# A change to a kernel

A Trainium2 kernel in raw Bass for eight cores. Each change is traced through the code before it is run; then its result is given, and at the end why.

## The inputs

From the reference program:

~~~python
D_MODEL = 2048
BATCH = 2
SEQ = 4096
DEPTH = 1
HEAD_DIM = 128
N_HEADS_DIL = 8
D_DIL = N_HEADS_DIL * HEAD_DIM
DIL_PATTERNS = ((128, 1), (512, 4), (2048, 16))
BLOCK = 128
N_GROUPS_SG = 4
SG_CHUNK = 128
SG_GROUP_DIM = 128
D_SG = N_GROUPS_SG * SG_GROUP_DIM
N_HEADS_MEM = 4
D_MEM_ATTN = N_HEADS_MEM * HEAD_DIM
N_MEM = 256
D_MIX = D_DIL + D_SG + D_MEM_ATTN
D_IN_PROJ = 3 * D_DIL + 2 * D_SG + D_MEM_ATTN
N_BUCKETS = 32
MAX_DISTANCE = 2048
D_FF = -(-(8 * D_MODEL) // (3 * 256)) * 256
DEEPNORM_ALPHA = (2 * DEPTH) ** 0.25
DEEPNORM_BETA = (8 * DEPTH) ** -0.25
LN_EPS = 1e-5
kernel_name = "hybrid_dilated_sgmlp_memxattn_deepnorm_block"
def setup_inputs(seed: int = 0) -> dict:
    key = jax.random.key(seed)
    ks = jax.random.split(key, 20)
    n = jax.random.normal
    f32 = jnp.float32
    return {
        "x": n(ks[0], (BATCH, SEQ, D_MODEL), f32),
        "mem": n(ks[1], (BATCH, N_MEM, D_MODEL), f32),
        "w_in": n(ks[2], (DEPTH, D_MODEL, D_IN_PROJ), f32) * D_MODEL ** -0.5,
        "rel_bias": n(ks[3], (N_BUCKETS, N_HEADS_DIL), f32) * 0.5,
        "sg_ln_g": 1.0 + 0.02 * n(ks[4], (DEPTH, D_SG), f32),
        "sg_ln_b": 0.02 * n(ks[5], (DEPTH, D_SG), f32),
        "w_spatial": n(ks[6], (DEPTH, N_GROUPS_SG, SG_CHUNK, SG_CHUNK), f32) * SG_CHUNK ** -0.5,
        "b_spatial": 1.0 + 0.02 * n(ks[7], (DEPTH, N_GROUPS_SG, SG_CHUNK), f32),
        "w_mem_kv": n(ks[8], (DEPTH, D_MODEL, 2 * D_MEM_ATTN), f32) * D_MODEL ** -0.5,
        "w_out": n(ks[9], (DEPTH, D_MIX, D_MODEL), f32) * (D_MIX ** -0.5 * DEEPNORM_BETA),
        "ln1_g": 1.0 + 0.02 * n(ks[10], (DEPTH, D_MODEL), f32),
        "ln1_b": 0.02 * n(ks[11], (DEPTH, D_MODEL), f32),
        "w_gate": n(ks[12], (DEPTH, D_MODEL, D_FF), f32) * D_MODEL ** -0.5,
        "w_up": n(ks[13], (DEPTH, D_MODEL, D_FF), f32) * D_MODEL ** -0.5,
        "w_down": n(ks[14], (DEPTH, D_FF, D_MODEL), f32) * (D_FF ** -0.5 * DEEPNORM_BETA),
        "ln2_g": 1.0 + 0.02 * n(ks[15], (DEPTH, D_MODEL), f32),
        "ln2_b": 0.02 * n(ks[16], (DEPTH, D_MODEL), f32),
    }
~~~

## The kernel

This version passes the check below. Parts that the changes do not touch are left out, as marked.

~~~python
import contextlib
import math
import numpy as np
import concourse.bass as bass
import concourse.mybir as mybir
from concourse.bass_utils import run_bass_kernel_spmd
F32 = mybir.dt.float32
BF16 = mybir.dt.bfloat16
AF = mybir.ActivationFunctionType
ALU = mybir.AluOpType
K = 1024
NF = 44
ALPHA = float(2.0 ** 0.25)
SCALE = float(128.0 ** -0.5)
LN_EPS = 1e-5
TZROW = 128 * 385 + 128
SBUF_BASE = 16512
GROW = 384
VOWN, VR1H, VR4H, V16A = 0, 1, 2, 3
NVST = 12
KS = [range(0, 1), range(1, 2)] + [range(2 * i, 2 * i + 2) for i in range(1, 8)]
KA = list(range(8, 16)) + list(range(7))
KB = KA + [7]
MEM_OF = {0: [0, 1], 1: [2], 2: [3], 3: [4], 4: [5], 5: [6], 6: [7], 7: []}
GU_ORDER = [(0, 0), (1, 0), (0, 1), (1, 1)] + [(f, tb) for f in range(2, NF) for tb in range(2)]
OWN_T = list(range(16, 24))
HALO_T = list(range(15, -1, -1))
V_ORDER = [(p, t) for p in range(4) for t in OWN_T] + [(p, t) for p in range(4) for t in HALO_T]
V_SEQ = {pt: n for n, pt in enumerate(V_ORDER)}
def head_units(h):
    units = [("r1", i) for i in range(4)] + [("r4", i) for i in range(4)] + [("r16", i) for i in range(4)]
    for j, i in enumerate(MEM_OF[h]):
        units.insert(6 + 4 * j, ("mem", i))
    return units
def feed_plan(sizes, n):
    left, pos, plan = sum(sizes), 0, []
    ends = [sum(sizes[:g + 1]) for g in range(len(sizes))]
    for i in range(n):
        q = -(-left // (2 * (n - i)))
        slots = []
        for _ in range(2):
            m = min(q, left)
            slots.append((m, [g for g, e in enumerate(ends) if pos < e <= pos + m]))
            pos, left = pos + m, left - m
        plan.append(slots)
    return plan
# ... lines 47 to 66 left out
def cols(t, start, step, n):
    return t[:, start:start + step * (n - 1) + 1:step]
def build_program():
    nc = bass.Bass("TRN2", target_bir_lowering=False)
    def din(name, shape):
        return nc.dram_tensor(name, shape, F32, kind="ExternalInput")
# ... lines 73 to 97 left out
    d_out = nc.dram_tensor("out", [1024, 2048], F32, kind="ExternalOutput")
    d_g = nc.dram_tensor("gtab", [1, 24 * GROW], F32)
    d_tz = nc.dram_tensor("tz", [1, 24 * TZROW], F32)
    d_vd = nc.dram_tensor("vd", [4, 3072 * 256], BF16)
    d_x1 = nc.dram_tensor("x1d", [1024, 2048], F32)
    def bcast_rows(handle, n):
        return bass.AP(handle, 0, [[0, 128], [1, n]])
    def piece(handle, i):
        return handle.ap()[i].rearrange("p (k c) -> p k c", c=256)
    def A(name, shape, dt, off):
        return nc.alloc_sbuf_tensor_at(name, shape, dt, offset=SBUF_BASE + int(off))
# ... lines 109 to 113 left out
    def headset(b, off):
        return dict(QT=A(f"QT{b}", [128, 1024], BF16, off), Q16=A(f"QS{b}", [128, 16, 64], BF16, off + 2 * K),
                    KN=A(f"KN{b}", [128, 1536], BF16, off + 4 * K), KH=A(f"KH{b}", [128, 16, 128], BF16, off + 7 * K),
                    KO=A(f"KO{b}", [128, 16, 64], BF16, off + 11 * K))
# ... lines 118 to 153 left out
    woc = [A(f"woc{c}", [128, 16, 512], BF16, 16 * c * K) for c in range(4)]
    x1T = A("x1T", [128, 16, 1024], BF16, 64 * K)
    xc0 = A("xc0", [128, 8, 512], F32, 128 * K)
    xr_off = [160 * K, 166 * K, 172 * K]
    xr = [A(f"xr{i}", [128, 1536], F32, xr_off[i]) for i in range(3)]
    ln1b = A("ln1b", [128, 2048], F32, 144 * K)
    xb = [A("xb0", [128, 2048], BF16, 152 * K), A("xb1", [128, 2048], BF16, 156 * K)]
    stats_c = A("stats_c", [128, 8, 4, 6], F32, 204 * K)
    mv_c = A("mv_c", [128, 8, 4], F32, 204 * K + 768)
    ln1g = A("ln1g", [128, 2048], F32, 196 * K)
    gu = [A("gu0", [128, 16, 256], BF16, 188 * K), A("gu1", [128, 16, 256], BF16, 180 * K),
          A("gu2", [128, 16, 256], BF16, 172 * K)]
    hTa = A("hTa", [128, 32, 1024], BF16, 0)
    hTb = A("hTb", [128, 12, 1024], BF16, 96 * K)
    sgt = [A("sgt0", [128, 512], F32, 196 * K), A("sgt1", [128, 512], F32, 198 * K)]
    wdb = [A("wdA", [128, NF, 256], BF16, 128 * K), A("wdB", [128, NF, 256], BF16, 150 * K)]
    Y0 = A("Y0", [128, 8, 256], F32, 120 * K)
    Y1 = A("Y1", [128, 4, 8, 256], F32, 64 * K)
    Y5 = A("Y5", [128, 3, 8, 256], F32, 172 * K)
    ln2g = A("ln2g", [128, 2048], F32, 128 * K)
    ln2b = A("ln2b", [128, 2048], F32, 136 * K)
    stats_d = A("stats_d", [128, 8, 8, 6], F32, 200 * K)
    mv_d = A("mv_d", [128, 8, 4], F32, 202 * K)
    def hT_ap(f, cs):
        return hTa[:, f, cs] if f < 32 else hTb[:, f - 32, cs]
    def Yt(c):
        return Y0[:, :, :] if c == 0 else Y1[:, c - 1, :, :] if c < 5 else Y5[:, c - 5, :, :]
    def xtile(k, t):
        if t < 16:
            return xTh[:, t // 4, k, (t % 4) * 128:(t % 4 + 1) * 128]
        return xTo[:, k, (t - 16) * 128:(t - 15) * 128]
    st_of, pt_of, st_prev, pt_prev = unit_buffers()
    qk_plan = {h: feed_plan([16] * 8, len(head_units(h))) for h in range(7)}
    wo_plan = feed_plan([15] * 8, 12)
    def qk_names(h):
        own = [("q", h, 0), ("q", h, 1), ("ko", h, 0), ("ko", h, 1)]
        halo = [("kh", h, 3), ("kh", h, 2), ("kh", h, 1), ("kh", h, 0)]
        return halo + own if h == 7 else own + halo
    def by_dve(name):
        if name[0] == "v":
            return V_SEQ[name[1:]] % 2 == 0
        if name[0] == "km":
            return name[1] % 2 == 0
        if name[0] == "vm":
            return name[2] % 2 == 0
        return name[0] in ("ko", "kh") and name[2] in ((0,) if name[0] == "ko" else (3, 1))
    with contextlib.ExitStack() as st:
        psf = [st.enter_context(nc.psum_tensor(f"psf{i}", [128, 512], F32)) for i in range(8)]
        def sem(name):
            return st.enter_context(nc.semaphore(name))
        full = [sem(f"full{b}") for b in range(8)]
        free = [sem(f"free{b}") for b in range(8)]
        p0_in = [sem(f"p0_in{s}") for s in range(9)]
        ring_in = [sem(f"ring_in{i}") for i in range(4)]
        xth_in = [sem(f"xth_in{i}") for i in range(4)]
        c0_in, c1_in, ln1g_in, ln1b_in, ln2_in = sem("c0_in"), sem("c1_in"), sem("ln1g_in"), sem("ln1b_in"), sem("ln2_in")
        mem_in, kvs_in = sem("mem_in"), [sem("kvs_in0"), sem("kvs_in1")]
        g_out, tz_out = sem("g_out"), sem("tz_out")
        vst_out = [sem(f"vst_out{i}") for i in range(NVST)]
        v1_in, v4_in, v16_in = sem("v1_in"), sem("v4_in"), sem("v16_in")
        t1_in, t4_in, t16_in = sem("t1_in"), sem("t4_in"), sem("t16_in")
        wo_in = [sem(f"wo_in{c}") for c in range(4)]
        xc0_in, xr_in = sem("xc0_in"), [sem(f"xr_in{i}") for i in range(3)]
        x1_out = [sem(f"x1_out{t}") for t in range(8)]
        gu_in, wd_in = [sem(f"gu_in{i}") for i in range(3)], [sem("wd_in0"), sem("wd_in1")]
        y_in, out_done = [sem(f"y_in{c}") for c in range(8)], sem("out_done")
        consts = sem("consts")
        sg_var, sg_std, vln_ready, mixed = sem("sg_var"), sem("sg_std"), sem("vln_ready"), sem("mixed")
        t16o_set = sem("t16o_set")
        p_ready = [sem(f"p_ready{i}") for i in range(4)]
        rdm_ready, rden, normed = sem("rdm_ready"), sem("rden"), sem("normed")
        ln1_var, ln1_std, x1_piece, xb_piece = sem("ln1_var"), sem("ln1_std"), sem("x1_piece"), sem("xb_piece")
        ln2_var, ln2_std, y_piece = sem("ln2_var"), sem("ln2_std"), sem("y_piece")
        dve_step, act_step = sem("dve_step"), sem("act_step")
        PS = {}
        def bank(name):
            return psf[PS[name][0]]
        def wait_full(e, name):
            e.wait_ge(full[PS[name][0]], PS[name][1])
        def wait_free(e, name):
            e.wait_ge(free[PS[name][0]], PS[name][1])
        p_nth, p_n = {}, [0] * 4
        for h in range(8):
            for u in head_units(h):
# ... lines 238 to 241 left out
        with nc.Block() as block:
            @block.tensor
            def _(e):
                def begin(name):
                    n = len(PS)
                    PS[name] = (n % 8, n // 8 + 1)
                    if n >= 8:
                        e.wait_ge(free[n % 8], n // 8)
                    return psf[n % 8]
                GT = [(g, tb) for g in range(4) for tb in range(2)]
                for g, tb in GT:
                    begin(("u", g, tb))
                for s in range(9):
# ... lines 255 to 260 left out
                    else:
                        for g, tb in GT:
# ... lines 263 to 265 left out
                            ins.then_inc(full[PS["u", g, tb][0]], 1)
                def group(name, lhs, rhs, width=512, n=16):
                    ps = begin(name)
                    for k in range(n):
                        ins = e.matmul(ps[:, 0:width], lhsT=lhs(k), rhs=rhs(k), start=(k == 0), stop=(k == n - 1))
                    ins.then_inc(full[PS[name][0]], 1)
# ... lines 272 to 281 left out
                def v_group(p, t):
                    group(("v", p, t), lambda k: xtile(k, t), lambda k: ring[p][:, k, :], 256)
                def mix_group(i):
                    g, half = i // 2, i % 2
                    pv = begin(("mix", i))[:, :].rearrange("p (c i) -> p c i", i=128)
                    e.wait_ge(vln_ready, 4 * half + 4)
                    for ch in range(4):
                        ins = e.matmul(pv[:, ch, :], lhsT=vln[:, 4 * half + ch, g * 128:(g + 1) * 128], rhs=wsTm[:, g, :],
                                       start=True, stop=True)
                    ins.then_inc(full[PS["mix", i][0]], 1)
# ... lines 292 to 299 left out
                def halo_values(p):
                    for t in HALO_T:
                        if p == 0 and t % 4 == 3:
                            e.wait_ge(xth_in[t // 4], 32)
                        v_group(p, t)
                def qm_groups(heads, slot, loads):
                    e.wait_ge(ring_in[slot], 16 * loads)
                    for h in heads:
                        for tb in range(2):
                            group(("qm", h, tb), lambda k: ring[slot][:, k, (h % 2) * 128:(h % 2 + 1) * 128],
                                  lambda k: xTo[:, k, tb * 512:(tb + 1) * 512])
# ... lines 311 to 325 left out
                def qk_feed(h):
                    e.wait_ge(ring_in[h % 2], 16 * (h // 2 + (2 if h % 2 == 0 else 3)))
                    sl = ring[h % 2]
                    for name in qk_names(h):
                        c0 = 0 if name[0] == "q" else 128
                        ps = begin(name)
                        for k in range(16):
                            rhs = xTh[:, name[2], k, :] if name[0] == "kh" else xTo[:, k, name[2] * 512:(name[2] + 1) * 512]
                            ins = e.matmul(ps[:, :], lhsT=sl[:, k, c0:c0 + 128], rhs=rhs, start=(k == 0), stop=(k == 15))
                            if k == 15:
                                ins.then_inc(full[PS[name][0]], 1)
                            yield
# ... lines 338 to 351 left out
                def scores(h, kind, i):
                    H = hs[h % 2]
# ... lines 354 to 463 left out
                def wo_mm(c, t, ps, j):
                    k = KB[j]
                    ins = e.matmul(ps[:, :], lhsT=ocatT[:, k, t * 128:(t + 1) * 128], rhs=woc[c][:, k, :],
                                   start=(j == 0), stop=(j == 15))
                    if j == 15:
                        ins.then_inc(full[PS["wo", t, c][0]], 1)
                def transposes(t):
                    e.wait_ge(xb_piece, 3 * t + 3)
                    for half in range(2):
                        pb = begin(("tr", t, half))[:, :].bitcast(BF16)
                        for kk in range(8):
                            k = half * 8 + kk
                            ins = e.transpose(out=pb[:, kk * 128:(kk + 1) * 128], in_=xb[t % 2][:, k * 128:(k + 1) * 128],
                                              identity=identb[:, :])
                        ins.then_inc(full[PS["tr", t, half][0]], 1)
                def wo_c0(t):
                    ps = begin(("wo0b", t))
                    e.matmul(ps[:, :], lhsT=ocatT[:, 7, t * 128:(t + 1) * 128], rhs=woc[0][:, 7, :],
                             start=True, stop=True).then_inc(full[PS["wo0b", t][0]], 1)
# ... lines 483 to 501 left out
                        if t == 0:
                            wo_mm(c, 0, held[c], 15)
                        else:
                            ps = begin(("wo", t, c))
                            for j in range(16):
                                wo_mm(c, t, ps, j)
                transposes(6)
                for n, (f, tb) in enumerate(GU_ORDER):
                    if tb == 0:
                        e.wait_ge(gu_in[f % 3], 16 * (f // 3 + 1))
                    if f == 0:
                        for t in range(4 * tb, 4 * tb + 4):
                            wait_free(e, ("tr", t, 1))
                    w = gu[f % 3]
                    group(("gate", f, tb), lambda k: w[:, k, 0:128], lambda k: x1T[:, k, tb * 512:(tb + 1) * 512])
                    if n == 1:
                        transposes(7)
                    group(("up", f, tb), lambda k: w[:, k, 128:256], lambda k: x1T[:, k, tb * 512:(tb + 1) * 512])
                for c in range(8):
                    e.wait_ge(wd_in[c % 2], 64 * (c // 2 + 1))
                    for t in range(8):
                        if c == 0 and t % 4 == 0:
                            wait_free(e, ("up", NF - 1, t // 4))
                        group(("dn", c, t), lambda k: hT_ap(k, slice(t * 128, (t + 1) * 128)), lambda k: wdb[c % 2][:, k, :], 256, NF)
            @block.scalar
            def _(e):
                steps = 0
                for g in range(4):
                    for tb in range(2):
                        name = ("u", g, tb)
                        wait_full(e, name)
                        e.activation(out=uT[:, g, tb * 512:(tb + 1) * 512], in_=bank(name)[:, :],
                                     func=AF.Gelu_apprx_tanh).then_inc(free[PS[name][0]], 1)
                for pi in range(2):
                    for t in range(8):
                        name = ("vg", pi, t)
                        wait_full(e, name)
                        e.activation(out=vg[:, t, pi * 256:(pi + 1) * 256], in_=bank(name)[:, 0:256],
                                     func=AF.Gelu_apprx_tanh).then_inc(free[PS[name][0]], 1)
                def v_evac(p, t):
                    n = V_SEQ[p, t]
                    if n % 2 == 0:
                        return
                    name = ("v", p, t)
                    wait_full(e, name)
                    if n >= NVST:
                        e.wait_ge(vst_out[n % NVST], 16 * (n // NVST))
                    e.copy(out=vst[n % NVST][:, :], in_=bank(name)[:, 0:256]).then_inc(free[PS[name][0]], 1)
                for p in range(4):
                    for j, t in enumerate(OWN_T):
                        v_evac(p, t)
                        if p < 2 and j % 2 == 1:
                            c = 4 * p + j // 2
                            e.wait_ge(sg_var, c + 1)
                            e.sqrt(out=mv_b[:, c, 2:3], in_=mv_b[:, c, 2:3]).then_inc(sg_std, 1)
                def qm_evacs(heads):
                    for h in heads:
                        for tb in range(2):
                            name = ("qm", h, tb)
                            wait_full(e, name)
                            e.mul(out=ocatT[:, 12 + h, tb * 512:(tb + 1) * 512], in_=bank(name)[:, :],
                                  mul=SCALE).then_inc(free[PS[name][0]], 1)
                for t in HALO_T:
                    v_evac(0, t)
                for h in (1, 3):
                    name = ("km", h)
                    wait_full(e, name)
                    e.copy(out=KmT[:, h, :], in_=bank(name)[:, 0:256]).then_inc(free[PS[name][0]], 1)
                for t in HALO_T:
                    v_evac(1, t)
# ... lines 572 to 574 left out
                for pi in range(2):
                    name = ("vm", pi, 1)
                    wait_full(e, name)
                    e.copy(out=Vm[:, 1, pi * 256:(pi + 1) * 256], in_=bank(name)[:, 0:256]).then_inc(free[PS[name][0]], 1)
                for t in HALO_T:
                    v_evac(2, t)
# ... lines 581 to 584 left out
                def qk_evac(name):
# ... lines 586 to 588 left out
                    H = hs[h % 2]
# ... lines 590 to 598 left out
                    else:
                        ins = e.copy(out=H["KH"][:, :, 32 * tb:32 * tb + 32], in_=by_16)
                    ins.then_inc(free[PS[name][0]], 1)
                def free_probabilities(key):
                    for was in pt_prev[key]:
                        if was is not None:
                            wait_full(e, ("mn", was[2]) if was[1] == "mem" else ("pv",) + was)
                def exps(h, kind, i):
                    key = (h, kind, i)
                    free_probabilities(key)
                    if kind == "mem":
                        for m in range(2):
                            name = ("ms", i, m)
                            wait_full(e, name)
                            e.activation(out=pTt[pt_of[key][m]][:, :], in_=bank(name)[:, :],
                                         func=AF.Exp).then_inc(free[PS[name][0]], 1)
                        return
                    s = pt_of[key][0]
# ... lines 617 to 621 left out
                def weighted_evac(h, kind, i):
                    if kind == "mem":
                        wait_full(e, ("md", i))
                        if i >= 1:
                            wait_free(e, ("mn", i - 1))
                        e.activation(out=rdm[:, :], in_=bank(("md", i))[:, :], func=AF.Ln).then_inc(free[PS["md", i][0]], 1)
                        wait_free(e, ("md", i))
                        e.activation(out=rdm[:, :], in_=rdm[:, :], func=AF.Exp, scale=-1.0).then_inc(rdm_ready, 1)
                    elif kind == "r1" and i % 2 == 1:
# ... lines 631 to 634 left out
                        e.copy(out=acc[:, :, 256 * i:256 * i + 256],
                               in_=bank(name)[:, :].rearrange("p (a q) -> p a q", a=2)).then_inc(free[PS[name][0]], 1)
                for name in qk_names(0):
                    qk_evac(name)
# ... lines 639 to 656 left out
                def ln1_copies(t):
                    if t >= 2:
                        wait_full(e, ("tr", t - 2, 1))
                    for i, (cs, src) in enumerate(((slice(0, 512), xc0[:, t, :]), (slice(512, 1280), xr[t % 3][:, 0:768]),
                                                   (slice(1280, 2048), xr[t % 3][:, 768:1536]))):
                        e.wait_ge(x1_piece, 3 * t + i + 1)
                        e.copy(out=xb[t % 2][:, cs], in_=src).then_inc(xb_piece, 1)
                def transposed(t):
                    for half in range(2):
                        name = ("tr", t, half)
                        wait_full(e, name)
                        e.copy(out=x1T[:, half * 8:half * 8 + 8, t * 128:(t + 1) * 128],
                               in_=bank(name)[:, :].bitcast(BF16).rearrange("p (k d) -> p k d", d=128)).then_inc(free[PS[name][0]], 1)
                for t in range(8):
                    if t >= 2:
# ... lines 672 to 679 left out
                for n, (f, tb) in enumerate(GU_ORDER):
                    name = ("gate", f, tb)
                    wait_full(e, name)
                    if f >= 1:
                        wait_free(e, ("up", f - 1, tb))
                    e.activation(out=sgt[tb][:, :], in_=bank(name)[:, :], func=AF.Silu).then_inc(free[PS[name][0]], 1)
                    if n == 1:
                        transposed(7)
                for t in range(8):
                    e.wait_ge(ln2_var, t + 1)
                    e.sqrt(out=mv_d[:, t, 2:3], in_=mv_d[:, t, 2:3]).then_inc(ln2_std, 1)
            @block.vector
            def _(e):
                steps = 0
                e.memset(relx[32:33, :], -30000.0).then_inc(dve_step, 1)
                steps += 1
                e.wait_ge(c0_in, 64)
                e.tensor_copy(out=identb[:, :], in_=identf[:, :]).then_inc(consts, 1)
                e.tensor_copy(out=vones[:, :, :], in_=validf[:, :].unsqueeze(2).broadcast_to([128, 4, 128])).then_inc(consts, 1)
                e.wait_ge(dve_step, steps)
                e.tensor_copy(out=relrep[:, :, :], in_=relx[:, :].unsqueeze(1).broadcast_to([33, 16, 8])).then_inc(consts, 1)
                e.wait_ge(c1_in, 80)
                e.tensor_tensor(out=wsTm[:, :, :], in0=wsTf[:, :, :], in1=trilf[:, :].unsqueeze(1).broadcast_to([128, 4, 128]),
                                op=ALU.mult).then_inc(consts, 1)
                for r in range(3):
                    name = ("rel", r)
                    wait_full(e, name)
                    e.tensor_copy(out=gsb[:, r, :], in_=bank(name)[:, 0:384]).then_inc(free[PS[name][0]], 1)
                def v_evac(p, t):
                    n = V_SEQ[p, t]
                    if n % 2 == 1:
                        return
                    name = ("v", p, t)
                    wait_full(e, name)
                    if n >= NVST:
                        e.wait_ge(vst_out[n % NVST], 16 * (n // NVST))
                    e.tensor_copy(out=vst[n % NVST][:, :], in_=bank(name)[:, 0:256]).then_inc(free[PS[name][0]], 1)
                for p in range(4):
                    for j, t in enumerate(OWN_T):
                        v_evac(p, t)
                        if p < 2 and j % 2 == 1:
# ... lines 721 to 723 left out
                            wait_free(e, ("vg", 1, c))
                            e.bn_stats(out=stats_b[:, c, :], in_=vg[:, c, :]).then_inc(dve_step, 1)
                            steps += 1
                            e.wait_ge(dve_step, steps)
                            e.bn_aggr(out=mv[:, 0:2], in_=stats_b[:, c, :]).then_inc(dve_step, 1)
                            steps += 1
                            e.wait_ge(dve_step, steps)
                            e.tensor_scalar_add(out=mv[:, 2:3], in0=mv[:, 1:2], scalar1=LN_EPS).then_inc(sg_var, 1)
                            e.wait_ge(sg_std, c + 1)
                            e.reciprocal(out=mv[:, 2:3], in_=mv[:, 2:3]).then_inc(dve_step, 1)
                            steps += 1
                            e.wait_ge(dve_step, steps)
                            e.scalar_tensor_tensor(out=vg[:, c, :], in0=vg[:, c, :], scalar=mv[:, 0:1], in1=sgg[:, :],
                                                   op0=ALU.subtract, op1=ALU.mult).then_inc(dve_step, 1)
                            steps += 1
                            e.wait_ge(dve_step, steps)
                            e.scalar_tensor_tensor(out=vln[:, c, :], in0=vg[:, c, :], scalar=mv[:, 2:3], in1=sgb[:, :],
                                                   op0=ALU.mult, op1=ALU.add).then_inc(vln_ready, 1)
                        if p >= 2 and j % 2 == 1:
                            i = 2 * (j // 2) + (p - 2)
# ... lines 744 to 749 left out
                            e.tensor_tensor(out=tmpA[:, :, :], in0=bank(name)[:, :].rearrange("p (c i) -> p c i", i=128),
                                            in1=bsbc[:, g, :].unsqueeze(1).broadcast_to([128, 4, 128]),
                                            op=ALU.add).then_inc(free[PS[name][0]], 1)
                            wait_free(e, name)
                            wait_free(e, ("u", g, half))
                            e.tensor_tensor(out=ocatT[:, 8 + g, half * 512:(half + 1) * 512],
                                            in0=tmpA[:, :, :].rearrange("p c i -> p (c i)"),
                                            in1=uT[:, g, half * 512:(half + 1) * 512], op=ALU.mult).then_inc(mixed, 1)
                for t in HALO_T:
                    v_evac(0, t)
                for h in (0, 2):
                    name = ("km", h)
                    wait_full(e, name)
                    e.tensor_copy(out=KmT[:, h, :], in_=bank(name)[:, 0:256]).then_inc(free[PS[name][0]], 1)
                for t in HALO_T:
                    v_evac(1, t)
                for pi in range(2):
                    name = ("vm", pi, 0)
                    wait_full(e, name)
                    e.tensor_copy(out=Vm[:, 0, pi * 256:(pi + 1) * 256], in_=bank(name)[:, 0:256]).then_inc(free[PS[name][0]], 1)
                for p in (2, 3):
                    for t in HALO_T:
# ... lines 772 to 774 left out
                def qk_evac(name):
# ... lines 776 to 778 left out
                    H = hs[h % 2]
# ... lines 780 to 785 left out
                    else:
                        if tb == 3:
                            e.tensor_copy(out=H["KN"][:, 0:512], in_=ps[:, :])
                        ins = e.tensor_copy(out=H["KH"][:, :, 32 * tb:32 * tb + 32], in_=by_16)
                    ins.then_inc(free[PS[name][0]], 1)
                def add_bias(h, kind, i):
                    if kind == "mem":
# ... lines 793 to 817 left out
                    else:
                        T = T1 if kind == "r1" else T4
                        ins = e.tensor_tensor(out=s[:, :].rearrange("p (b j) -> p b j", b=2),
                                              in0=ps[:, :].rearrange("p (b j) -> p b j", b=2),
                                              in1=T[:, :].unsqueeze(1).broadcast_to([128, 2, 256]), op=ALU.add)
                    ins.then_inc(free[PS[name][0]], 1)
                def weighted_evac(h, kind, i):
                    if kind == "mem":
# ... lines 826 to 829 left out
                        e.tensor_tensor(out=ocatT[:, 12 + hm, tb * 512:(tb + 1) * 512], in0=bank(name)[:, :], in1=rdm[:, :],
                                        op=ALU.mult).then_inc(free[PS[name][0]], 1)
                        return
                    name = ("pv", h, kind, i)
# ... lines 834 to 849 left out
                    else:
# ... lines 851 to 854 left out
                        ins = e.tensor_tensor(out=to, in0=ps[:, :].rearrange("p (a c i) -> p a c i", a=2, i=64), in1=to, op=ALU.add)
                    ins.then_inc(free[PS[name][0]], 1)
                def head_norm(h):
                    e.wait_ge(rden, h + 1)
                    e.tensor_tensor(out=ocatT[:, h, :], in0=acc[:, 0, :], in1=acc[:, 1, :], op=ALU.mult).then_inc(normed, 1)
                def wo0_evac(t):
                    name = ("wo0", t)
                    wait_full(e, name)
                    if t == 0:
                        e.wait_ge(xc0_in, 16)
                    e.scalar_tensor_tensor(out=xc0[:, t, :], in0=xc0[:, t, :], scalar=ALPHA, in1=bank(name)[:, :],
                                           op0=ALU.mult, op1=ALU.add).then_inc(free[PS[name][0]], 1)
                for name in qk_names(0):
                    qk_evac(name)
# ... lines 869 to 888 left out
                def wo0b_evac(t):
                    name = ("wo0b", t)
                    wait_full(e, name)
                    wait_free(e, ("wo0", t))
                    e.tensor_tensor(out=xc0[:, t, :], in0=bank(name)[:, :], in1=xc0[:, t, :],
                                    op=ALU.add).then_inc(free[PS[name][0]], 1)
                    wait_free(e, name)
                    e.bn_stats(out=stats_c[:, t, 0, :], in_=xc0[:, t, :])
                def wo_evac(t, c):
                    name = ("wo", t, c)
                    wait_full(e, name)
                    if c == 1:
                        e.wait_ge(xr_in[t % 3], 16 * (t // 3 + 1))
                    ap = xr[t % 3][:, (c - 1) * 512:c * 512]
                    e.scalar_tensor_tensor(out=ap, in0=ap, scalar=ALPHA, in1=bank(name)[:, :], op0=ALU.mult,
                                           op1=ALU.add).then_inc(free[PS[name][0]], 1)
                    wait_free(e, name)
                    return e.bn_stats(out=stats_c[:, t, c, :], in_=ap)
                def ln1_norm(t, steps):
                    mv = mv_c[:, t, :]
                    e.wait_ge(ln1_std, t + 1)
                    e.reciprocal(out=mv[:, 2:3], in_=mv[:, 2:3]).then_inc(dve_step, 1)
                    steps += 1
                    e.wait_ge(dve_step, steps)
                    if t == 0:
                        e.wait_ge(ln1g_in, 16)
                        e.wait_ge(ln1b_in, 16)
                    for ap, cs in ((xc0[:, t, :], slice(0, 512)), (xr[t % 3][:, 0:768], slice(512, 1280)),
                                   (xr[t % 3][:, 768:1536], slice(1280, 2048))):
                        e.scalar_tensor_tensor(out=ap, in0=ap, scalar=mv[:, 0:1], in1=ln1g[:, cs], op0=ALU.subtract,
                                               op1=ALU.mult).then_inc(dve_step, 1)
                        steps += 1
                        e.wait_ge(dve_step, steps)
                        e.scalar_tensor_tensor(out=ap, in0=ap, scalar=mv[:, 2:3], in1=ln1b[:, cs], op0=ALU.mult,
                                               op1=ALU.add).then_inc(x1_piece, 1)
                    return steps
                for t in range(8):
# ... lines 926 to 929 left out
                    wo_evac(t, 2)
                    wo_evac(t, 3).then_inc(dve_step, 1)
                    steps += 1
                    e.wait_ge(dve_step, steps)
                    e.bn_aggr(out=mv_c[:, t, 0:2], in_=stats_c[:, t, :, :].rearrange("p c s -> p (c s)")).then_inc(dve_step, 1)
                    steps += 1
                    e.wait_ge(dve_step, steps)
                    e.tensor_scalar_add(out=mv_c[:, t, 2:3], in0=mv_c[:, t, 1:2], scalar1=LN_EPS).then_inc(ln1_var, 1)
                steps = ln1_norm(7, steps)
                for f, tb in GU_ORDER:
                    name = ("up", f, tb)
                    wait_full(e, name)
                    wait_free(e, ("gate", f, tb))
                    e.tensor_tensor(out=hT_ap(f, slice(tb * 512, (tb + 1) * 512)), in0=bank(name)[:, :], in1=sgt[tb][:, :],
                                    op=ALU.mult).then_inc(free[PS[name][0]], 1)
                def ln2_norm(t, steps):
                    mv = mv_d[:, t, :]
                    e.wait_ge(ln2_std, t + 1)
                    e.reciprocal(out=mv[:, 2:3], in_=mv[:, 2:3]).then_inc(dve_step, 1)
                    steps += 1
                    e.wait_ge(dve_step, steps)
                    if t == 0:
                        e.wait_ge(ln2_in, 32)
                    for ap, lo, n in ((Y1[:, :, t, :], 0 + 256, 4), (Y5[:, :, t, :], 1280, 3), (Y0[:, t:t + 1, :], 0, 1)):
                        g_ap = ln2g[:, lo:lo + 256 * n].rearrange("p (c d) -> p c d", d=256)
                        b_ap = ln2b[:, lo:lo + 256 * n].rearrange("p (c d) -> p c d", d=256)
                        e.scalar_tensor_tensor(out=ap, in0=ap, scalar=mv[:, 0:1], in1=g_ap, op0=ALU.subtract,
                                               op1=ALU.mult).then_inc(dve_step, 1)
                        steps += 1
                        e.wait_ge(dve_step, steps)
                        e.scalar_tensor_tensor(out=ap, in0=ap, scalar=mv[:, 2:3], in1=b_ap, op0=ALU.mult,
                                               op1=ALU.add).then_inc(y_piece, 1)
                    return steps
                for c in range(8):
                    e.wait_ge(y_in[c], 16)
                    for t in range(8):
                        name = ("dn", c, t)
                        ap = Yt(c)[:, t, :]
                        wait_full(e, name)
                        e.scalar_tensor_tensor(out=ap, in0=ap, scalar=ALPHA, in1=bank(name)[:, 0:256], op0=ALU.mult,
                                               op1=ALU.add).then_inc(free[PS[name][0]], 1)
                        wait_free(e, name)
                        ins = e.bn_stats(out=stats_d[:, t, c, :], in_=ap)
                        if c == 7:
                            ins.then_inc(dve_step, 1)
                            steps += 1
                            e.wait_ge(dve_step, steps)
                            e.bn_aggr(out=mv_d[:, t, 0:2], in_=stats_d[:, t, :, :].rearrange("p c s -> p (c s)")).then_inc(dve_step, 1)
                            steps += 1
                            e.wait_ge(dve_step, steps)
                            e.tensor_scalar_add(out=mv_d[:, t, 2:3], in0=mv_d[:, t, 1:2], scalar1=LN_EPS).then_inc(ln2_var, 1)
                            if t >= 1:
                                steps = ln2_norm(t - 1, steps)
                steps = ln2_norm(7, steps)
            @block.gpsimd
            def _(e):
                def cast(out, in_):
                    return e.dma_start(out=out, in_=in_, max_dma_last_dim=4096)
                xTo_v = d_xTo.ap().rearrange("p (k t) -> p k t", t=1024)
                winu_v = d_winu.ap().rearrange("p (k c) -> p k c", c=512)
                for s in range(9):
                    ks = slice(KS[s][0], KS[s][-1] + 1)
                    cast(uw[:, ks, :], winu_v[:, ks, :]).then_inc(p0_in[s], 16)
                    cast(xTo[:, ks, :], xTo_v[:, ks, :]).then_inc(p0_in[s], 16)
                cast(ring[2][:, :, :], piece(d_winsg, 0)).then_inc(ring_in[2], 16)
                cast(ring[3][:, :, :], piece(d_winsg, 1)).then_inc(ring_in[3], 16)
                wait_full(e, ("u", 3, 1))
                cast(ring[0][:, :, :], piece(d_winv, 0)).then_inc(ring_in[0], 16)
                cast(ring[1][:, :, :], piece(d_winv, 1)).then_inc(ring_in[1], 16)
                def load_xTh(tb):
                    v = d_xTh.ap()[tb].rearrange("p (k t) -> p k t", t=512)
                    for i in range(2):
                        cast(xTh[:, tb, 8 * i:8 * i + 8, :], v[:, 8 * i:8 * i + 8, :]).then_inc(xth_in[tb], 16)
# ... lines 1003 to 1031 left out
                def load_wo(c):
                    v = d_wout.ap()[c].rearrange("p (k c) -> p k c", c=512)
                    for i in range(2):
                        cast(woc[c][:, 8 * i:8 * i + 8, :], v[:, 8 * i:8 * i + 8, :]).then_inc(wo_in[c], 16)
# ... lines 1036 to 1041 left out
                def load_gu(f):
                    cast(gu[f % 3][:, :, :], piece(d_wgu, f)).then_inc(gu_in[f % 3], 16)
# ... lines 1044 to 1049 left out
                def load_wd(c):
                    v = d_wd.ap()[c].rearrange("p (k c) -> p k c", c=256)
                    for i in range(4):
                        cast(wdb[c % 2][:, 11 * i:11 * i + 11, :], v[:, 11 * i:11 * i + 11, :]).then_inc(wd_in[c % 2], 16)
                for f in range(NF - 3):
                    wait_full(e, ("up", f, 1))
                    load_gu(f + 3)
                    if f in (8, 16):
# ... lines 1058 to 1062 left out
                for c in range(2, 8):
                    wait_full(e, ("dn", c - 2, 7))
                    load_wd(c)
            @block.sync
            def _(e):
# ... lines 1068 to 1083 left out
                def vsrc(h, tok, dims):
                    return bass.AP(d_vd, ((h // 2) * 3072 + tok) * 256 + (h % 2) * 128, dims)
                def load_V1(h):
                    e.dma_start(out=Vt[:, 0:9, :], in_=vsrc(h, 1920, [[256, 128], [128 * 256, 9], [1, 128]])).then_inc(v1_in, 16)
                    e.dma_start(out=T1[:, :], in_=bass.AP(d_tz, (3 * h) * TZROW + 127, [[384, 128], [1, 256]])).then_inc(t1_in, 16)
                def load_V4(h):
                    for m in range(3):
                        e.dma_start(out=Vt[:, 9 + 4 * m:13 + 4 * m, :],
                                    in_=vsrc(h, 1536 + 512 * m, [[4 * 256, 128], [256, 4], [1, 128]])).then_inc(v4_in, 16)
                    e.dma_start(out=T4[:, :], in_=bass.AP(d_tz, (3 * h + 1) * TZROW + 127, [[384, 128], [1, 256]])).then_inc(t4_in, 16)
                def load_V16(h):
                    e.dma_start(out=Vt[:, 21:37, :], in_=vsrc(h, 0, [[16 * 256, 128], [256, 16], [1, 128]])).then_inc(v16_in, 16)
                    for ci in range(2):
                        e.dma_start(out=Vt[64 * ci:64 * ci + 64, 37:45, :],
                                    in_=vsrc(h, 2048 + ci, [[16 * 256, 64], [2 * 256, 8], [1, 128]])).then_inc(v16_in, 16)
                    off = (3 * h + 2) * TZROW + 127
                    e.dma_start(out=T16h[:, :], in_=bass.AP(d_tz, off + 128, [[384, 128], [1, 64]])).then_inc(t16_in, 16)
                    e.dma_start(out=T16o[0:64, 0:64], in_=bass.AP(d_tz, off, [[384, 64], [1, 64]])).then_inc(t16_in, 16)
                    e.dma_start(out=T16o[64:128, 64:128], in_=bass.AP(d_tz, off, [[384, 64], [1, 64]])).then_inc(t16_in, 16)
# ... lines 1103 to 1120 left out
                def load_xr(t):
                    e.dma_start(out=xr[t % 3][:, :], in_=d_xo.ap()[t * 128:(t + 1) * 128, 512:2048]).then_inc(xr_in[t % 3], 16)
# ... lines 1123 to 1125 left out
                e.wait_ge(normed, 8)
                e.dma_start(out=ln1g[:, :], in_=bcast_rows(d_ln1g, 2048)).then_inc(ln1g_in, 16)
                e.dma_start(out=ln1b[:, :], in_=bcast_rows(d_ln1b, 2048)).then_inc(ln1b_in, 16)
                load_xr(2)
                for t in range(8):
                    e.wait_ge(x1_piece, 3 * t + 3)
                    e.dma_start(out=d_x1.ap()[t * 128:(t + 1) * 128, 0:512], in_=xc0[:, t, :]).then_inc(x1_out[t], 16)
                    e.dma_start(out=d_x1.ap()[t * 128:(t + 1) * 128, 512:2048], in_=xr[t % 3][:, :]).then_inc(x1_out[t], 16)
                    if t + 3 < 8:
                        e.wait_ge(xb_piece, 3 * t + 3)
                        e.wait_ge(x1_out[t], 32)
                        load_xr(t + 3)
                x1_v = d_x1.ap().rearrange("(t p) c -> p t c", p=128)
                for t in range(8):
                    e.wait_ge(x1_out[t], 32)
                wait_full(e, ("wo", 7, 3))
                e.dma_start(out=Y0[:, :, :], in_=x1_v[:, :, 0:256]).then_inc(y_in[0], 16)
                wait_full(e, ("up", NF - 1, 1))
                for c in range(1, 8):
                    e.dma_start(out=Yt(c), in_=x1_v[:, :, c * 256:(c + 1) * 256]).then_inc(y_in[c], 16)
                wait_full(e, ("dn", 6, 7))
                e.dma_start(out=ln2g[:, :], in_=bcast_rows(d_ln2g, 2048)).then_inc(ln2_in, 16)
                e.dma_start(out=ln2b[:, :], in_=bcast_rows(d_ln2b, 2048)).then_inc(ln2_in, 16)
                n = 0
                for t in range(8):
                    rows = slice(t * 128, (t + 1) * 128)
                    for ap, lo, w in ((Y1[:, :, t, :], 256, 4), (Y5[:, :, t, :], 1280, 3), (Y0[:, t:t + 1, :], 0, 1)):
                        n += 1
                        e.wait_ge(y_piece, n)
                        e.dma_start(out=d_out.ap()[rows, lo:lo + 256 * w].rearrange("p (c d) -> p c d", d=256),
                                    in_=ap).then_inc(out_done, 16)
                e.wait_ge(out_done, 16 * n)
    return nc
def _tile_k(w):
    kd, c = w.shape
    return np.ascontiguousarray(w.reshape(kd // 128, 128, c).transpose(1, 0, 2)).reshape(128, (kd // 128) * c)
def _t5_bucket(dist):
    d = np.maximum(dist, 1).astype(np.float32)
    large = 16 + (np.log(d / np.float32(16)) / np.float32(math.log(2048 / 16)) * np.float32(16)).astype(np.int32)
    large = np.minimum(large, 31)
    return np.where(dist < 16, dist, large)
_NC_CACHE = {}
def kernel(x, mem, w_in, rel_bias, sg_ln_g, sg_ln_b, w_spatial, b_spatial, w_mem_kv, w_out,
           ln1_g, ln1_b, w_gate, w_up, w_down, ln2_g, ln2_b):
    f32 = np.float32
    x = np.asarray(x, f32)
    mem = np.asarray(mem, f32)
    w_in0 = np.asarray(w_in, f32)[0]
    wkv0 = np.asarray(w_mem_kv, f32)[0]
    wout0 = np.asarray(w_out, f32)[0]
# ... lines 1176 to 1211 left out
        lo = 1024 * q - 2048
# ... lines 1213 to 1237 left out
~~~

## The check

Each version is built for the chip and then run in the instruction-level simulator with its race detector on. The run must end, and the outputs must be finite and agree with the reference within bounds. A version can fail by a data race, a semaphore race, a deadlock, NaN or inf, wrong values, a read of memory that it has not written, or a refusal by the build. The simulator fills memory that was never written with NaN and refuses most reads of bytes that still belong to an earlier tile.

## Change 1, to the kernel above

~~~diff
--- before.py
+++ after.py
@@ -23,6 +23,8 @@
 KB = KA + [7]
 MEM_OF = {0: [0, 1], 1: [2], 2: [3], 3: [4], 4: [5], 5: [6], 6: [7], 7: []}
 GU_ORDER = [(0, 0), (1, 0), (0, 1), (1, 1)] + [(f, tb) for f in range(2, NF) for tb in range(2)]
+DN_ORDER = ([(c, t) for c in range(6) for t in range(8)] + [(6, t) for t in range(4)] + [(7, t) for t in range(4)]
+            + [(c, t) for t in range(4, 8) for c in (6, 7)])
 OWN_T = list(range(16, 24))
 HALO_T = list(range(15, -1, -1))
 V_ORDER = [(p, t) for p in range(4) for t in OWN_T] + [(p, t) for p in range(4) for t in HALO_T]
@@ -169,15 +171,18 @@
     wdb = [A("wdA", [128, NF, 256], BF16, 128 * K), A("wdB", [128, NF, 256], BF16, 150 * K)]
     Y0 = A("Y0", [128, 8, 256], F32, 120 * K)
     Y1 = A("Y1", [128, 4, 8, 256], F32, 64 * K)
-    Y5 = A("Y5", [128, 3, 8, 256], F32, 172 * K)
-    ln2g = A("ln2g", [128, 2048], F32, 128 * K)
-    ln2b = A("ln2b", [128, 2048], F32, 136 * K)
-    stats_d = A("stats_d", [128, 8, 8, 6], F32, 200 * K)
-    mv_d = A("mv_d", [128, 8, 4], F32, 202 * K)
+    Y5 = A("Y5", [128, 8, 256], F32, 172 * K)
+    Yr = [A(f"Yr{i}", [128, 512], F32, (180 + 2 * i) * K) for i in range(3)]
+    ln2g = A("ln2g", [128, 2048], F32, 186 * K)
+    ln2b = A("ln2b", [128, 2048], F32, 194 * K)
+    stats_d = A("stats_d", [128, 8, 8, 6], F32, 202 * K)
+    mv_d = A("mv_d", [128, 8, 4], F32, 203 * K + 512)
     def hT_ap(f, cs):
         return hTa[:, f, cs] if f < 32 else hTb[:, f - 32, cs]
-    def Yt(c):
-        return Y0[:, :, :] if c == 0 else Y1[:, c - 1, :, :] if c < 5 else Y5[:, c - 5, :, :]
+    def Yc(c):
+        return Y0[:, :, :] if c == 0 else Y1[:, c - 1, :, :] if c < 5 else Y5[:, :, :]
+    def Yt(c, t):
+        return Yc(c)[:, t, :] if c < 6 else Yr[t % 3][:, (c - 6) * 256:(c - 5) * 256]
     def xtile(k, t):
         if t < 16:
             return xTh[:, t // 4, k, (t % 4) * 128:(t % 4 + 1) * 128]
@@ -216,7 +221,8 @@
         xc0_in, xr_in = sem("xc0_in"), [sem(f"xr_in{i}") for i in range(3)]
         x1_out = [sem(f"x1_out{t}") for t in range(8)]
         gu_in, wd_in = [sem(f"gu_in{i}") for i in range(3)], [sem("wd_in0"), sem("wd_in1")]
-        y_in, out_done = [sem(f"y_in{c}") for c in range(8)], sem("out_done")
+        y_in, out_done = [sem(f"y_in{c}") for c in range(6)], sem("out_done")
+        yr_in, yr_out = [sem(f"yr_in{i}") for i in range(3)], [sem(f"yr_out{i}") for i in range(3)]
         consts = sem("consts")
         sg_var, sg_std, vln_ready, mixed = sem("sg_var"), sem("sg_std"), sem("vln_ready"), sem("mixed")
         t16o_set = sem("t16o_set")
@@ -517,12 +523,12 @@
                     if n == 1:
                         transposes(7)
                     group(("up", f, tb), lambda k: w[:, k, 128:256], lambda k: x1T[:, k, tb * 512:(tb + 1) * 512])
-                for c in range(8):
-                    e.wait_ge(wd_in[c % 2], 64 * (c // 2 + 1))
-                    for t in range(8):
-                        if c == 0 and t % 4 == 0:
-                            wait_free(e, ("up", NF - 1, t // 4))
-                        group(("dn", c, t), lambda k: hT_ap(k, slice(t * 128, (t + 1) * 128)), lambda k: wdb[c % 2][:, k, :], 256, NF)
+                for c, t in DN_ORDER:
+                    if t == 0:
+                        e.wait_ge(wd_in[c % 2], 64 * (c // 2 + 1))
+                    if c == 0 and t % 4 == 0:
+                        wait_free(e, ("up", NF - 1, t // 4))
+                    group(("dn", c, t), lambda k: hT_ap(k, slice(t * 128, (t + 1) * 128)), lambda k: wdb[c % 2][:, k, :], 256, NF)
             @block.scalar
             def _(e):
                 steps = 0
@@ -950,7 +956,8 @@
                     e.wait_ge(dve_step, steps)
                     if t == 0:
                         e.wait_ge(ln2_in, 32)
-                    for ap, lo, n in ((Y1[:, :, t, :], 0 + 256, 4), (Y5[:, :, t, :], 1280, 3), (Y0[:, t:t + 1, :], 0, 1)):
+                    for ap, lo, n in ((Y1[:, :, t, :], 256, 4), (Y5[:, t:t + 1, :], 1280, 1), (Y0[:, t:t + 1, :], 0, 1),
+                                      (Yr[t % 3][:, :].rearrange("p (c d) -> p c d", d=256), 1536, 2)):
                         g_ap = ln2g[:, lo:lo + 256 * n].rearrange("p (c d) -> p c d", d=256)
                         b_ap = ln2b[:, lo:lo + 256 * n].rearrange("p (c d) -> p c d", d=256)
                         e.scalar_tensor_tensor(out=ap, in0=ap, scalar=mv[:, 0:1], in1=g_ap, op0=ALU.subtract,
@@ -960,26 +967,29 @@
                         e.scalar_tensor_tensor(out=ap, in0=ap, scalar=mv[:, 2:3], in1=b_ap, op0=ALU.mult,
                                                op1=ALU.add).then_inc(y_piece, 1)
                     return steps
-                for c in range(8):
-                    e.wait_ge(y_in[c], 16)
-                    for t in range(8):
-                        name = ("dn", c, t)
-                        ap = Yt(c)[:, t, :]
-                        wait_full(e, name)
-                        e.scalar_tensor_tensor(out=ap, in0=ap, scalar=ALPHA, in1=bank(name)[:, 0:256], op0=ALU.mult,
-                                               op1=ALU.add).then_inc(free[PS[name][0]], 1)
-                        wait_free(e, name)
-                        ins = e.bn_stats(out=stats_d[:, t, c, :], in_=ap)
-                        if c == 7:
-                            ins.then_inc(dve_step, 1)
-                            steps += 1
-                            e.wait_ge(dve_step, steps)
-                            e.bn_aggr(out=mv_d[:, t, 0:2], in_=stats_d[:, t, :, :].rearrange("p c s -> p (c s)")).then_inc(dve_step, 1)
-                            steps += 1
-                            e.wait_ge(dve_step, steps)
-                            e.tensor_scalar_add(out=mv_d[:, t, 2:3], in0=mv_d[:, t, 1:2], scalar1=LN_EPS).then_inc(ln2_var, 1)
-                            if t >= 1:
-                                steps = ln2_norm(t - 1, steps)
+                for c, t in DN_ORDER:
+                    name = ("dn", c, t)
+                    ap = Yt(c, t)
+                    if c < 6:
+                        if t == 0:
+                            e.wait_ge(y_in[c], 16)
+                    else:
+                        e.wait_ge(yr_in[t % 3], 16 * (t // 3 + 1))
+                    wait_full(e, name)
+                    e.scalar_tensor_tensor(out=ap, in0=ap, scalar=ALPHA, in1=bank(name)[:, 0:256], op0=ALU.mult,
+                                           op1=ALU.add).then_inc(free[PS[name][0]], 1)
+                    wait_free(e, name)
+                    ins = e.bn_stats(out=stats_d[:, t, c, :], in_=ap)
+                    if c == 7:
+                        ins.then_inc(dve_step, 1)
+                        steps += 1
+                        e.wait_ge(dve_step, steps)
+                        e.bn_aggr(out=mv_d[:, t, 0:2], in_=stats_d[:, t, :, :].rearrange("p c s -> p (c s)")).then_inc(dve_step, 1)
+                        steps += 1
+                        e.wait_ge(dve_step, steps)
+                        e.tensor_scalar_add(out=mv_d[:, t, 2:3], in0=mv_d[:, t, 1:2], scalar1=LN_EPS).then_inc(ln2_var, 1)
+                        if t >= 1:
+                            steps = ln2_norm(t - 1, steps)
                 steps = ln2_norm(7, steps)
             @block.gpsimd
             def _(e):
@@ -1141,20 +1151,29 @@
                 wait_full(e, ("wo", 7, 3))
                 e.dma_start(out=Y0[:, :, :], in_=x1_v[:, :, 0:256]).then_inc(y_in[0], 16)
                 wait_full(e, ("up", NF - 1, 1))
-                for c in range(1, 8):
-                    e.dma_start(out=Yt(c), in_=x1_v[:, :, c * 256:(c + 1) * 256]).then_inc(y_in[c], 16)
-                wait_full(e, ("dn", 6, 7))
+                for c in range(1, 6):
+                    e.dma_start(out=Yc(c), in_=x1_v[:, :, c * 256:(c + 1) * 256]).then_inc(y_in[c], 16)
+                wait_free(e, ("up", NF - 1, 1))
+                def load_Yr(t):
+                    e.dma_start(out=Yr[t % 3][:, :], in_=d_x1.ap()[t * 128:(t + 1) * 128, 1536:2048]).then_inc(yr_in[t % 3], 16)
+                for t in range(3):
+                    load_Yr(t)
                 e.dma_start(out=ln2g[:, :], in_=bcast_rows(d_ln2g, 2048)).then_inc(ln2_in, 16)
                 e.dma_start(out=ln2b[:, :], in_=bcast_rows(d_ln2b, 2048)).then_inc(ln2_in, 16)
-                n = 0
                 for t in range(8):
                     rows = slice(t * 128, (t + 1) * 128)
-                    for ap, lo, w in ((Y1[:, :, t, :], 256, 4), (Y5[:, :, t, :], 1280, 3), (Y0[:, t:t + 1, :], 0, 1)):
-                        n += 1
-                        e.wait_ge(y_piece, n)
+                    for i, (ap, lo, w) in enumerate(((Y1[:, :, t, :], 256, 4), (Y5[:, t:t + 1, :], 1280, 1), (Y0[:, t:t + 1, :], 0, 1))):
+                        e.wait_ge(y_piece, 4 * t + i + 1)
                         e.dma_start(out=d_out.ap()[rows, lo:lo + 256 * w].rearrange("p (c d) -> p c d", d=256),
                                     in_=ap).then_inc(out_done, 16)
-                e.wait_ge(out_done, 16 * n)
+                    e.wait_ge(y_piece, 4 * t + 4)
+                    e.dma_start(out=d_out.ap()[rows, 1536:2048], in_=Yr[t % 3][:, :]).then_inc(yr_out[t % 3], 16)
+                    if t + 3 < 8:
+                        e.wait_ge(yr_out[t % 3], 16 * (t // 3 + 1))
+                        load_Yr(t + 3)
+                e.wait_ge(out_done, 16 * 24)
+                for i in range(3):
+                    e.wait_ge(yr_out[i], 16 * (3 if i < 2 else 2))
     return nc
 def _tile_k(w):
     kd, c = w.shape
~~~

### Trace

1. The diff, hunk by hunk.
 - `DN_ORDER` is new: a list of (c, t) pairs for the down projection.
 - `Y5` shrinks to [128, 8, 256] at 172K; three `Yr` buffers of [128, 512] F32 appear at 180K, 182K, 184K; `ln2g` moves to 186K, `ln2b` to 194K, `stats_d` to 202K, `mv_d` to 203K+512. `Yt` becomes `Yc(c)` and `Yt(c, t)`.
 - `y_in` drops to six semaphores; `yr_in[3]` and `yr_out[3]` are added.
 - The tensor loop over dn groups follows `DN_ORDER`.
 - `ln2_norm` has four pieces per t, the last one `Yr[t % 3]`.
 - The vector dn loop follows `DN_ORDER` and waits `yr_in` for c of 6 or 7.
 - The sync queue loads `Yr` by t, loads ln2 constants earlier, and stores and reloads `Yr` inside the output loop.

2. `DN_ORDER` written out. First come (0,0) to (5,7), 48 entries. Then (6,0), (6,1), (6,2), (6,3). Then (7,0), (7,1), (7,2), (7,3). Then (6,4), (7,4), (6,5), (7,5), (6,6), (7,6), (6,7), (7,7). That is 48+4+4+8 = 64, with no pair missing.

3. Addresses. `Y5` is 8*256*4 = 8K, so 172K to 180K. Each `Yr` is 2K: 180K to 186K in all. `ln2g` is 186K to 194K and `ln2b` 194K to 202K. `stats_d` holds 8*8*6*4 = 1536 bytes, ending at 203K+512, where `mv_d` starts with 128 bytes, below `stats_c` at 204K. `wdB` ends at 150K+22K = 172K. The new tensors are mutually disjoint.

4. Do the earlier ln2 loads overwrite live data? `ln2g` and `ln2b` now cover parts of gu1 (180K to 188K), gu0 (188K to 196K) and sgt0/sgt1 (196K to 200K). The sync queue passes `wait_full(e, ("up", NF - 1, 1))`, after the last gate and up matmuls, so the gu slots are dead. The vector engine still reads `sgt[1]` after that, but the new `wait_free(e, ("up", NF - 1, 1))` is met by the multiply that makes that read. `sgt[0]` was read by the preceding vector multiply, and the Trainium skill's PSUM page calls the VectorE queue strict FIFO. The scalar writes of sgt precede those reads through the gate `free` waits. `ln1g` at 196K to 204K had its last vector read in `ln1_norm(7, steps)`, before this loop. Those overlaps are closed by that wait.

5. First `Y5` and `Yr` loads. `Y5` lies on gu2, whose last user is f = 41, before up(43,1). `Yr` lies on gu1, used by f = 43, also covered. The source rows of d_x1 were completed by `e.wait_ge(x1_out[t], 32)` for all t. No unordered access is found there.

6. Weight slots in the new order. At (6,0) the tensor queue waits `wd_in[0]` >= 64*4 = 256, and at (7,0) `wd_in[1]` >= 256. The pool queue issues `load_wd(6)` after dn(4,7) and `load_wd(7)` after dn(5,7), both before any c = 6 entry. Interleaving c = 6 and 7 therefore finds both slots resident.

7. PSUM. The tensor and vector loops share `DN_ORDER`, so allocation and release of banks have one sequence. Eight banks allow the tensor queue to run at most eight groups ahead of the vector release. It needs no more than that order for progress, provided the vector queue proceeds.

8. Vector waits for the tail, with values. For c >= 6 the line is `e.wait_ge(yr_in[t % 3], 16 * (t // 3 + 1))`.
 - (6,0): `yr_in[0]` >= 16. (6,1): `yr_in[1]` >= 16. (6,2): `yr_in[2]` >= 16. The first three `load_Yr` calls supply all of these.
 - (6,3): t % 3 = 0 and t // 3 + 1 = 2, so `yr_in[0]` >= 32. This needs a second load into slot 0, that is `load_Yr(3)`.

9. Who issues `load_Yr(3)`, and when? On the sync queue it is in the t = 0 trip: `if t + 3 < 8:`, after `e.wait_ge(yr_out[0], 16)`. That semaphore is raised by the store of `Yr[0]`, issued after `e.wait_ge(y_piece, 4 * t + 4)`, here 4. Before that the same trip waits y_piece 1, 2 and 3. `y_piece` is raised only in `ln2_norm`, and its fourth increment comes from the `Yr[0]` piece of `ln2_norm(0)`.

10. When does `ln2_norm(0)` run? The call is `if t >= 1: steps = ln2_norm(t - 1, steps)` under `if c == 7`. So `ln2_norm(0)` follows entry (7,1). In `DN_ORDER`, (7,1) stands after (6,3) and (7,0). Could some other path raise `y_piece`? The only other call is `ln2_norm(7, steps)` after the loop. Could another instruction raise `yr_in[0]` a second time? Only `load_Yr` increments it, and of the first three calls only t = 0 uses slot 0.

11. The cycle follows. The vector queue stands at (6,3) on `yr_in[0]` >= 32, holding 16. The sync queue stands at `y_piece` >= 1, holding 0. The vector queue would raise `y_piece` only after passing (6,3). Neither side depends on timing, so no schedule escapes. The tensor queue may finish (6,3) and a few c = 7 groups, then stops for want of free banks; the scalar queue waits for `ln2_var` >= 1.

12. Remaining places. `ln2_norm` operands: `Yr` viewed as [128, 2, 256] matches `ln2g[:, 1536:2048]` as two by 256, and the n = 1 pieces match as well. All are F32 SBUF operands of the vector engine. `y_piece` totals 32, matching `4 * t + 4` at t = 7. `out_done` receives 3*8 = 24 DMAs, and `yr_out` receives 3, 3 and 2, matching the final waits. Later reloads, such as t = 4 needing y_piece 8 from `ln2_norm(1)` after (7,2), would be ordered, but they lie behind the block.

13. Weighing. The moves of `ln2g` and `ln2b` are covered by the added `wait_free`, the weight slots hold, and counts agree. One fault is certain on every schedule: four tiles of c = 6 are taken before any c = 7 tile, while `Yr` has three slots and a slot is reloaded only after the norm of its tile. No earlier race was found on the printed lines. The forecast is a deadlock, with the vector queue stuck at (6,3) and the sync queue stuck on the first `y_piece`.

Verdict before the run: it deadlocks (chance of passing: 2 in 100).

### Result

The version deadlocked.

~~~text
DeadlockException: Deadlock detected!
simulate(): machine quiescent with 5 timeline(s) still parked — deadlock:
  Core 0: DVE waits for SP, SP waits for DVE.
  Core 0: DVE is stuck at I-15029 (EventSemaphore, just before kernel.py:979): yr_in0 (Sem189) is 16 and must be >= 32. SP I-15878 (DMACopy, kernel.py:1158) would add 16, but comes 9 instructions after I-15869, where SP is stuck; 1 more instruction would add to it.
  Core 0: SP is stuck at I-15869 (EventSemaphore, just before kernel.py:1167): y_piece (Sem214) is 0 and must be >= 1. DVE I-15058 (TensorScalarPtr, kernel.py:967) would add 1, but comes 29 instructions after I-15029, where DVE is stuck; 31 more instructions would add to it.
  Core 0: ACT is stuck at I-13266 (EventSemaphore, just before kernel.py:696): ln2_var (Sem212) is 0 and must be >= 1. DVE I-15042 (TensorScalarPtr, kernel.py:990) would add 1, but comes 13 instructions after I-15029, where DVE is stuck; 7 more instructions would add to it.
  Core 0: PE is stuck at I-11881 (EventSemaphore, just before kernel.py:276): free6 (Sem114) is 89 and must be >= 90. DVE I-15031 (TensorScalarPtr, kernel.py:979) would add 1, but comes 2 instructions after I-15029, where DVE is stuck; 1 more instruction would add to it.
  Core 0: PL is stuck at I-15961 (EventSemaphore, just after kernel.py:997): barrier_Pool_Activation_PE_DVE_SP_gather (Sem96) is 0 and must be >= 4. ACT I-15952 (Drain, just after kernel.py:696) would add 1, but comes 17 instructions after I-13266, where ACT is stuck; 3 more instructions would add to it.
~~~

## Trying a fix

Steps 8 to 11 found this: `yr_in0` is 16 against 32 at (6,3), and `y_piece` is 0 against 1. `DN_ORDER` must take at most three c = 6 tiles, one for each `Yr` slot, before c = 7 starts and `ln2_norm` can release a slot.

~~~diff
--- before.py
+++ after.py
@@ -24,6 +24,6 @@
 MEM_OF = {0: [0, 1], 1: [2], 2: [3], 3: [4], 4: [5], 5: [6], 6: [7], 7: []}
 GU_ORDER = [(0, 0), (1, 0), (0, 1), (1, 1)] + [(f, tb) for f in range(2, NF) for tb in range(2)]
-DN_ORDER = ([(c, t) for c in range(6) for t in range(8)] + [(6, t) for t in range(4)] + [(7, t) for t in range(4)]
-            + [(c, t) for t in range(4, 8) for c in (6, 7)])
+DN_ORDER = ([(c, t) for c in range(6) for t in range(8)] + [(6, t) for t in range(3)] + [(7, t) for t in range(3)]
+            + [(c, t) for t in range(3, 8) for c in (6, 7)])
 OWN_T = list(range(16, 24))
 HALO_T = list(range(15, -1, -1))
~~~

`ln2_norm(0)` and `ln2_norm(1)` now precede (6,3), and each later (6,t) follows (7,t-2), whose entry calls `ln2_norm(t - 3)`. Every reload therefore has its release. The order still holds 48 + 3 + 3 + 10 = 64 pairs, and semaphore totals and addresses stay the same. The remaining risk is a race in the moved buffers or reloads that the deadlock hid; the printed waits appear to cover them. Chance of passing: 93 in 100.

The patched version passed the check.

The pass confirms that every reload now gets its release; no hunk was tested alone, and the patched version was not run on a chip. The patch cures the fault, adds no wait and keeps the three slots. It gives up one c = 6 group between `load_wd(7)`'s trigger, (5,7), and (7,0). "Must take at most three" is loose: with three slots, the limit runs up to (7,1), the entry that calls `ln2_norm(0)`.

## Why change 1 failed

The rule comes from the code: with a ring whose slots reload only after their tile's norm, the tiles begun before the first norm must not exceed the slots. The original kernel held c = 5 to 7 whole in `Y5` and reloaded none of it, so none of its `y_in` loads waited on `ln2_norm`.

A chip would hang too (not run): the Trainium skill's hang guide lists unsatisfiable semaphore waits as a cause.

The trace in hindsight. The forecast was right. Steps 8 to 11 decided it.

Step 11 is incomplete where it says PE may finish "(6,3) and a few c = 7 groups". PE lacks the bank that (6,3) holds, so it runs seven groups past (6,3): (7,0) to (7,3), (6,4), (7,4) and (6,5). Two of those have c = 6.

The other counts hold: 64 entries, `wd_in` 256, `y_piece` 32, `out_done` 24 DMAs, `yr_out` 3, 3 and 2. The failing run stopped before any reload; the patched version went through all five and passed, which bears out the addresses of steps 3 to 5 and the counts of step 12. Steps 8 to 11 rest on printed lines. Step 6 does not wholly: its 256 counts the loads for c = 0 and c = 1, whose calls are not printed; the pass bears it out. Step 6 is also false where it puts both issues before any c = 6 entry: `load_wd(7)` waits for (5,7) and nothing orders it before (6,0). What makes slot 1 resident is the `wd_in[1]` wait at (7,0).

To carry over. When a loop order is changed around a small ring of buffers, count the tiles begun before the first instruction that lets a slot be reloaded. If they exceed the slots and that instruction sits later on the waiting engine's own queue, the wait cannot be met. Check each later tile in the same way, against the release of the tile that held its slot before.
